# A change to a kernel

A Trainium2 kernel in Tile. Each change is traced through the code before it is run; then its result is given, and at the end why.

## The inputs

From the reference program:

~~~python
D_MODEL = 1024
BATCH = 1
SEQ = 512
DEPTH = 1
N_HEADS = 4
HEAD_DIM = D_MODEL // 8
MIX_W = N_HEADS * HEAD_DIM
N_BRANCH = 3
CHUNK = 64
GLA_RANK = 16
GLA_TAU = 16
CONV_K = 4
D_FF = 4 * D_MODEL
EPS = 1e-6
kernel_name = 'hybrid_mlstm_gla_gdn_block'
_first_inputs = setup_inputs
_narrow_inputs = setup_inputs
~~~

The reference program's inputs, by name, type and shape:

~~~text
x: float32 [1, 512, 1024]
w_in: float32 [1, 1024, 9248]
b_if: float32 [1, 8]
w_gla_lr: float32 [1, 16, 512]
b_gla: float32 [1, 512]
conv_gdn: float32 [1, 4, 1536]
a_log: float32 [1, 4]
dt_bias: float32 [1, 4]
g_norm_mix: float32 [1, 1024]
g_norm_mlp: float32 [1, 1024]
g_head_mlstm: float32 [1, 512]
g_head_gla: float32 [1, 512]
g_head_gdn: float32 [1, 512]
w_up: float32 [1, 3, 512, 1024]
w_out: float32 [1, 1024, 1024]
w_mlp_in: float32 [1, 1024, 4096]
w_mlp_out: float32 [1, 4096, 1024]
g_final: float32 [1024]
~~~

## The kernel

This version passes the check below. Parts that the changes do not touch are left out, as marked.

~~~python
from contextlib import ExitStack
import concourse.bass as bass
import concourse.tile as tile
from concourse import mybir
from concourse._compat import with_exitstack
F32 = mybir.dt.float32
F32R = mybir.dt.float32r
I32 = mybir.dt.int32
U8 = mybir.dt.uint8
AF = mybir.ActivationFunctionType
ALU = mybir.AluOpType
P = 128
D = 1024
S = 512
H = 4
NC = 4
MW = 512
DFF = 4096
EPS = 1e-6
NEG = -1.0e30
NWARM = 9
NSLOT = 44
C_ID, C_M0, C_M1, C_SGN, C_LV, C_N = 0, 128, 256, 384, 385, 449
P_GMIX, P_GMLP, P_GM, P_GL, P_GD, P_BGLA, P_CONV, P_BIAS, P_ALOG, P_N = 0, 8, 16, 20, 24, 28, 32, 80, 81, 82
T_DK, T_DV, T_DQ, T_MQ, T_MK, T_LQ, T_LK, T_GATE = 0, 2, 4, 6, 8, 10, 12, 14
G_DZ, G_MV, G_MO, G_LV, G_LR = 0, 1, 2, 3, 4
SETS = {AF.Exp: (0,), AF.Tanh: (0, 2), AF.Sigmoid: (2,), AF.Ln: (5,), AF.Sqrt: (3,)}
CROSS = 0.15
SLACK = 1.5
STRETCH = 1.0
EVAC = 1.0
LEAVE = 1.5
INORDER = ("w", "mq", "raw", "wh", "wl")
RESERVE = {"s": 6, "m": 1}
MARGIN = {"vector": 1.1, "scalar": 1.05}
WORDS = {"vector": {"copy": "tensor_copy", "mul": "tensor_scalar_mul"}, "scalar": {"copy": "copy", "mul": "mul"}}
class View:
    def __init__(self, t, chain, sh):
        self.t, self.chain, self.sh = t, chain, sh
    shape = property(lambda self: self.sh.shape)
    def __getitem__(self, i):
        return View(self.t, self.chain + (("__getitem__", (i,), {}),), self.sh[i])
    def __getattr__(self, name):
        def call(*a, **k):
            return View(self.t, self.chain + ((name, a, k),), getattr(self.sh, name)(*a, **k))
        return call
    def real(self):
        v = self.t.real
        for name, a, k in self.chain:
            v = getattr(v, name)(*a, **k)
        return v
# ... lines 52 to 72 left out
    def __init__(self, cls, name, dt, n, shape, whole):
        self.cls, self.name, self.dt, self.n, self.shape, self.whole = cls, name, dt, n, shape, whole
        self.real = None
        self.acc = []
        self.ops = []
class Op:
    __slots__ = ("i", "eng", "calls", "cost", "lat", "preds", "succs", "tiles", "main", "fset", "kind", "start", "fin", "lst", "npred", "ready", "new", "tag", "nbytes", "evac", "alts", "soft")
class Graph:
    def __init__(self, nc):
        self.nc = nc
        self.ops = []
        self.main_key = None
        self.open = None
        self.shadow = __import__("concourse.bacc", fromlist=["Bacc"]).Bacc("TRN2", target_bir_lowering=False, num_devices=1)
        self.ntile = 0
        self.gate, self.soft = [], []
        self.tensor, self.vector, self.scalar, self.gpsimd, self.sync = (Eng(self, e) for e in ("tensor", "vector", "scalar", "gpsimd", "sync"))
        self.either = Eng(self, "either")
    def tile(self, cls, shape, dt, name, whole=False):
        n = 1
        for x in shape[1:]:
            n *= x
        self.ntile += 1
        t = Tile_(cls, name, dt, n, list(shape), whole)
        return View(t, (), self.shadow.dram_tensor(f"{name}_{self.ntile}", tuple(shape), dt, kind="Internal").ap())
    def dram(self, name, shape):
        ap = self.nc.dram_tensor(name, shape, F32, kind="Internal").ap()
        t = Tile_(None, name, F32, 0, shape, True)
        t.real = ap
        return View(t, (), ap)
    def after(self, view):
        self.gate = [o for o, w, *_ in view.t.acc if w]
    def follow(self, view):
        self.soft = [o for o, w, *_ in view.t.acc if w]
    def group(self, key):
        g = self
        class G:
            def __enter__(self):
                g.main_key = key
            def __exit__(self, *a):
                g.main_key, g.open = None, None
        return G()
# ... lines 115 to 160 left out
    def cost(self, eng, method, a, k, op):
# ... lines 162 to 168 left out
        if method == "dma_start":
            op.nbytes = 4 * n * np_
            return (0.46 if eng != "gpsimd" else 1.0), 2.0
        if eng == "tensor":
            if method == "transpose":
# ... lines 174 to 231 left out
        def offer(o):
            l = end + 5 - o.cost
            for s in o.succs:
                l = min(l, s.lst - self.edge(o, s) - o.cost)
            o.evac = o.eng != "tensor" and any(t.whole for t in o.tiles)
            if o in pin:
                l = min(l, pin[o])
            elif o.evac:
                l = min(l, max((pin[p] + p.cost for p in o.preds if p in pin), default=1e9) + EVAC)
            heapq.heappush(heap, (-l, -o.i, o))
# ... lines 242 to 260 left out
    def edge(self, p, o):
        if p.kind == "dma":
            return 2.0 + p.nbytes / 190e3 + 0.1
        if p.eng == o.eng:
            return 0.03 if p.eng != "tensor" else 0.0
        if not o.preds[p] and p.eng == "tensor":
            return CROSS
        return p.lat + CROSS - 0.05
    def run(self, mains, caps, horizon, verbose=False):
        ops = self.ops
        free = {"tensor": 0.7, "vector": 0.7, "scalar": 0.7, "gpsimd": 0.7, "sync": 0.7}
        cand = {e: [] for e in free}
        aset = None
# ... lines 274 to 280 left out
        def offer(o):
            for e in o.alts or (o.eng,):
                cand[e].append(o)
# ... lines 284 to 314 left out
        def slots_at(o, new, T):
# ... lines 316 to 321 left out
            for c, n in need.items():
# ... lines 323 to 330 left out
                T = max(T, f[n - have - 1])
            return T
        while done < total:
# ... lines 334 to 337 left out
            for e, fr in free.items():
# ... lines 339 to 349 left out
                for o in pool:
                    T = max(fr, o.ready)
# ... lines 352 to 354 left out
                    if new:
# ... lines 356 to 360 left out
                        if not o.evac:
                            T = max(T, o.lst - h - relax)
                        T = slots_at(o, new, T)
# ... lines 364 to 445 left out
    def emit(self, order, pools, phys):
        nc = self.nc
        for o in order:
            for t in o.tiles:
                if t.real is not None:
                    continue
                if t.cls in phys:
                    pool, tag, shape, kw = phys[t.cls]
                    v = pool.tile(list(shape), t.dt, name=t.name, tag=tag)
# ... lines 455 to 461 left out
                else:
                    t.real = pools["cp"].tile(list(t.shape), t.dt, name=t.name, tag=t.name)
# ... lines 464 to 469 left out
    def __init__(self, g, name):
        self.g, self.name = g, name
    def __getattr__(self, method):
        return lambda *a, **k: self.g.record(self.name, method, a, k)
def plan():
    seq = """warm mv mo dk0 mq1 sc mk0 dq1 dq0 mk1 mq0 dk1 gt01 dv0 gt00 dv1 gt02 lq0 gt03 gt20 up00 up02 lk0 lq1 lv lk1 up03 dz up01
    gt22 gt13 up20 gt12 gt21 up21 lr gt23 up22 up23 gt10 up10 up12 gt11 up11 up13 wo mi00 mi01 mi02 mi03""".split()
    for g in range(1, 8):
        seq += [x if x[0] == "p" else f"mi{g}{x[1]}" for x in "c0 p1 p5 c1 p7 p6 c2 p3 p4 c3 p2".replace("p", f"p{g - 1}").split()]
    seq = {k: i for i, k in enumerate(seq + ["mo7"])}
    size = {"s": (NSLOT, [P, S]), "w": (5, [P, S]), "mq": (4, [P, 256]), "raw": (3, [P, 1024]),
            "wh": (3, [P, 1024]), "wl": (3, [P, 1024]), "uh": (1, [P, 8 * S]), "ul": (1, [P, 8 * S]), "g": (4, [P, 512]), "m": (4, [P, 512])}
    for n, b in ((1, 8), (2, 8), (4, 24), (16, 8), (P, 6)):
        size[f"t{n}"] = (b, [P, n])
    return seq, size, {"s": 60.0}
@with_exitstack
def hybrid_block(ctx, tc, xT, w_cm, w_tm, w_sc, w_up, w_out, w_mi, w_mo, w_lr, prm, cst, g_fin, x_tm, out):
    nc = Graph(tc.nc)
    write_block(nc, xT, w_cm, w_tm, w_sc, w_up, w_out, w_mi, w_mo, w_lr, prm, cst, g_fin, x_tm, out)
    seq, size, horizon = plan()
    order = nc.schedule({k: n for k, (n, _) in size.items()}, seq, horizon)
    pools, phys = {"cp": ctx.enter_context(tc.tile_pool(name="cp", bufs=1))}, {}
    for k, (n, shape) in size.items():
        kw = {"space": bass.MemoryType.PSUM} if k in ("g", "m") else {}
        phys[k] = (ctx.enter_context(tc.tile_pool(name=f"p_{k}", bufs=n, **kw)), k, shape, {})
    with tc.manual_schedule():
        nc.emit(order, pools, phys)
def write_block(nc, xT, w_cm, w_tm, w_sc, w_up, w_out, w_mi, w_mo, w_lr, prm, cst, g_fin, x_tm, out):
    def slot(name, dt=F32, n=S):
        return nc.tile("s", [P, n], dt, name)
    def tmp(name, dt=F32):
        return nc.tile("s", [P, S], dt, name)
    def gps(name):
        return nc.tile("g", [P, 512], F32, name, whole=True)
    def mps(name):
        return nc.tile("m", [P, 512], F32, name, whole=True)
    def small(name, n, dt=F32):
        return nc.tile(f"t{n}", [P, n], dt, name)
    def one(name, shape, dt=F32):
        return nc.tile(name, shape, dt, name)
    def h4(t):
        return t.rearrange("p (a b) -> p a b", a=4)
    def bc(col, n=P):
        return col.unsqueeze(2).broadcast_to([col.shape[0], col.shape[1], n])
    def blk(i, w=P):
        return slice(i * w, (i + 1) * w)
    def mm(o, a, b, start=True, stop=True):
        nc.tensor.matmul(o, a, b, start=start, stop=stop)
    def tr(o, a, idn=None):
        nc.tensor.transpose(o, a, ident if idn is None else idn)
    stage = ["mv"]
    def mm3(ps, ah, al, bh, bl, first, last):
        with nc.group(stage[0]):
            nc.tensor.matmul(ps, al, bh, start=first, stop=False)
            nc.tensor.matmul(ps, ah, bl, start=False, stop=False)
            nc.tensor.matmul(ps, ah, bh, start=False, stop=last)
    def rsqrt(o, v, n):
        i = small("rs_i", n, I32)
        t = small("rs_t", n)
        y = i.bitcast(F32)
        nc.vector.tensor_single_scalar(i, v.bitcast(I32), 1, op=ALU.logical_shift_right)
        nc.vector.tensor_scalar(i, i, -1.0, float(0x5F3759DF), op0=ALU.mult, op1=ALU.add)
        for k in range(3):
            nc.vector.tensor_mul(t, y, y)
            nc.vector.scalar_tensor_tensor(t, t, -0.5, v, op0=ALU.mult, op1=ALU.mult)
            nc.vector.scalar_tensor_tensor(o if k == 2 else y, t, 1.5, y, op0=ALU.add, op1=ALU.mult)
# ... lines 536 to 541 left out
    xh = nc.tile("uh", [P, 8, S], F32R, "xh")
    xl = nc.tile("ul", [P, 8, S], F32R, "xl")
# ... lines 544 to 549 left out
    for i in range(NWARM):
        with nc.group("warm"):
            mm(pmv[3][:, :P], onem, onem)
    def gen_u():
        ss = small("ss", 4)
# ... lines 555 to 568 left out
        for t in range(4):
            mm(prb[:, blk(t)], onem, dg[:, blk(t)])
        rb = slot("rb")
        nc.scalar.copy(rb, prb)
        for k in range(8):
            uf = tmp(f"uf{k}")
            nc.vector.scalar_tensor_tensor(uf, xk[k], pr[:, P_GMIX + k:P_GMIX + k + 1], rb, op0=ALU.mult, op1=ALU.mult)
            nc.either.copy(xh[:, k], uf)
            nc.vector.tensor_sub(xl[:, k], uf, xh[:, k].bitcast(F32))
    def load_w(src, name):
        a, b = src.shape[1], src.shape[2]
        r = nc.tile("raw", [P, a, b], F32, name + "r")
        nc.sync.dma_start(r, src)
        h_ = nc.tile("wh", [P, a, b], F32R, name + "h")
        l_ = nc.tile("wl", [P, a, b], F32R, name + "l")
        nc.either.copy(h_, r)
        nc.vector.tensor_sub(l_, r, h_.bitcast(F32))
        return h_, l_
    def load_w1(src, name, eng=None):
        r = slot(name + "r")
        nc.sync.dma_start(r, src)
        h_, l_ = slot(name + "h", F32R), slot(name + "l", F32R)
        if eng:
            nc.vector.tensor_copy(h_, r)
        else:
            nc.either.copy(h_, r)
        nc.vector.tensor_sub(l_, r, h_.bitcast(F32))
        return h_, l_
    def proj_cm(idx, name, evac):
        stage[0] = name
        for j in range(2):
            wh, wl = load_w(w_cm[2 * idx + j], f"{name}{j}")
            ps = gps(f"{name}p{j}")
            for k in range(8):
                mm3(ps, wh[:, k], wl[:, k], xh[:, k], xl[:, k], k == 0, k == 7)
            evac(j, ps)
# ... lines 605 to 617 left out
    def silu2_to(dst, ps, name):
        sg = tmp(name)
        nc.scalar.activation(sg, ps, AF.Tanh, scale=0.5)
        nc.vector.scalar_tensor_tensor(dst, sg, 1.0, ps, op0=ALU.add, op1=ALU.mult)
    def softplus_(yt, nm):
        e = tmp(nm + "e")
        nc.scalar.activation(e, yt, AF.Abs)
        nc.scalar.activation(e, e, AF.Exp, scale=-1.0)
        ln = tmp(nm + "ln")
        nc.scalar.activation(ln, e, AF.Ln, bias=1.0)
        w = tmp(nm + "w")
        nc.vector.tensor_scalar(w, e, 1.0, -1.0, op0=ALU.add, op1=ALU.add)
        nc.vector.tensor_sub(e, e, w)
        nc.vector.tensor_add(ln, ln, e)
        nc.vector.scalar_tensor_tensor(yt, yt, 0.0, ln, op0=ALU.max, op1=ALU.add)
    def branch_out(tok, gcol, nm, res):
        for h in range(4):
            ps = mps(f"{nm}o{h}")
            for c in range(4):
                tr(ps[:, blk(c)], tok[c][:, blk(h)])
            g = pr[:, gcol + h:gcol + h + 1]
            hh = slot(f"{nm}hh{h}", F32R)
            hl = slot(f"{nm}hl{h}", F32R)
            nc.either.mul(hh, ps, g)
            nc.vector.scalar_tensor_tensor(hl, ps, g, hh.bitcast(F32), op0=ALU.mult, op1=ALU.subtract)
            res.append((hh, hl))
    mv, smo = [None] * 4, [None] * 4
    def mv_evac(t, ps):
        v = one(f"mv{t}", [P, 516]).rearrange("p (h d) -> p h d", h=4)
        nc.gpsimd.memset(v[:, :, P:P + 1], 1.0)
        nc.scalar.copy(v[:, :, :P], h4(ps))
        mv[t] = v
    def smo_evac(t, ps):
        smo[t] = slot(f"smo{t}")
        nc.scalar.activation(smo[t], ps, AF.Sigmoid, scale=rc[:, t:t + 1])
# ... lines 653 to 687 left out
    def hc(i):
        return (cw[:, i] if isinstance(i, int) else i).rearrange("p (h c) -> p h c", h=4)
    NB, BETA, NBE, ENM, EKT, RK, RQ = range(7)
# ... lines 691 to 695 left out
    def gen_scalars():
        nc.scalar.copy(rows[:96], psc[:96])
        nc.vector.tensor_sub(rows[32:64], psc[32:64], rows[32:64].bitcast(F32))
        y = tmp("scy")
# ... lines 700 to 706 left out
        csum = tmp("csum")
        nc.gpsimd.memset(csum, 0.0)
        one = ones.broadcast_to([P, S])
        nc.vector.tensor_tensor_scan(csum[32:36], one[32:36], y[32:36], 0.0, op0=ALU.mult, op1=ALU.add)
# ... lines 711 to 758 left out
        def f(j, ps):
            h = h0 + j
            w = lambda i: pr[:, P_CONV + (which * 4 + h) * 4 + i:P_CONV + (which * 4 + h) * 4 + i + 1]
            a = slot(f"cv{which}{h}")
            nc.either.mul(a, ps, w(3))
            for d in (1, 2, 3):
                nc.vector.scalar_tensor_tensor(a[:, d:], ps[:, :S - d], w(3 - d), a[:, d:], op0=ALU.mult, op1=ALU.add)
            sg = tmp("cvs")
            nc.scalar.activation(sg, a, AF.Tanh, scale=0.5)
            nc.vector.scalar_tensor_tensor(a, sg, 1.0, a, op0=ALU.add, op1=ALU.mult)
            dst[h] = a
        return f
    knh, knT, bvh = [None] * 4, [None] * 4, [None] * 4
    def gen_k(h):
# ... lines 773 to 788 left out
        t = slot(f"knT{h}")
        nc.either.copy(t, pk)
        knT[h] = t
        nc.vector.tensor_mul(h4(k_), h4(k_), bc(cw[:, EKT, blk(h, 4)]))
    def gen_v(h):
        pv = mps(f"pv{h}")
        for c in range(4):
            tr(pv[:, blk(c)], vc[h][:, blk(c)])
        t = slot(f"bv{h}")
        nc.vector.tensor_mul(h4(t), h4(pv), bc(cw[:, BETA, blk(h, 4)]))
        bvh[h] = t
    ub = slot("ub")
    ub4 = ub.rearrange("p (c h t) -> p c h t", c=4, h=4)
    def gen_q(h):
# ... lines 803 to 805 left out
        for u in range(2):
            pg = mps(f"pg{h}{u}")
            for cc in range(2):
                c = u * 2 + cc
                kk = knT[h][:, blk(c)]
                mm(pg[:, cc * 256:cc * 256 + P], kk, qc[h][:, blk(c)])
                mm(pg[:, cc * 256 + P:cc * 256 + 256], kk, kk)
            ev = em[h][u].rearrange("p c a b -> p (c a b)")
            nc.vector.tensor_mul(ev, ev, pg)
    def gen_ub():
        for i in range(4):
            sl = blk(i, 32)
            nc.either.mul(ub4[sl].rearrange("p c h t -> p h c t"), eall[sl, :, :, 1, sl], -1.0)
    def gen_rq():
        ssq = one("ssq", [P, 16])
        for h in range(4):
            pq = mps(f"pqt{h}")
            for c in range(4):
                tr(pq[:, blk(c)], qc[h][:, blk(c)])
            for c in range(4):
                nc.scalar.activation(small("sqk", P), pq[:, blk(c)], AF.Square, accum_out=ssq[:, 4 * h + c:4 * h + c + 1])
        nc.vector.tensor_scalar(ssq, ssq, float(P), 4.0 * float(P) * EPS, op0=ALU.mult, op1=ALU.add)
        rsqrt(cw[:, RQ], ssq, 16)
    dz = [None] * 4
    hdT = []
    def gen_gdn():
        scu = nc.dram("scr_u", (4, 32, 16, 32))
        scx = nc.dram("scr_x", (4, 16, 32, 32))
        Z = one("Z", [64, 32, 32])
        nc.sync.dma_start(scu.rearrange("i s c t -> (i s) (c t)"), ub)
        for i in range(4):
            nc.sync.dma_start(Z[blk(i, 16)], scu[i].rearrange("s c t -> c s t"))
        Zf = Z.rearrange("p a b -> p (a b)")
        tm = one("tmU", [64, 256])
        for s in range(30, 0, -1):
            n = 31 - s
            t_ = tm[:, :s * n].rearrange("p (a b) -> p a b", a=s)
            nc.vector.tensor_mul(t_, Z[:, 0:s, s:s + 1].broadcast_to([64, s, n]), Z[:, s:s + 1, s + 1:].broadcast_to([64, s, n]))
            nc.vector.tensor_add(Z[:, 0:s, s + 1:], Z[:, 0:s, s + 1:], t_)
        nc.gpsimd.memset(Zf[:, ::33], 1.0)
        nc.sync.dma_start(scx.rearrange("i c s t -> (i c) (s t)"), Zf)
        xb = slot("xb")
        for i in range(4):
            nc.sync.dma_start(xb[blk(i, 32)].rearrange("p (c t) -> p c t", c=16), scx[i].rearrange("c s t -> s c t"))
        xb4 = xb.rearrange("p (c h t) -> p c h t", c=4, h=4)
        xn = slot("xn")
        xn4 = xn.rearrange("p (c h t) -> p c h t", c=4, h=4)
        nc.vector.transpose(xn, xb)
        for i in range(4):
            nc.either.copy(eall[blk(i, 32), :, :, 1, blk(i, 32)], xb4[blk(i, 32)].rearrange("p c h t -> p h c t"))
        pY = mps("pY")
        for c in range(4):
            for h in range(4):
                o = blk(c * 4 + h, 32)
                for i in (0, 2):
                    mm(pY[blk(i + 1, 32), o], em[h][c // 2][blk(i, 32), c % 2, 1, blk(i + 1, 32)], xn4[blk(i, 32), c, h, :])
        Yt = slot("Yt")
        for i in (1, 3):
            nc.either.mul(Yt[blk(i, 32)], pY[blk(i, 32)], -1.0)
        pZ = mps("pZ")
        pT = mps("pT")
        for c in range(4):
            for h in range(4):
                o = blk(c * 4 + h, 32)
                e = em[h][c // 2][:, c % 2, 1]
                for i in (0, 2):
                    mm(pZ[blk(i, 32), o], Yt[blk(i + 1, 32), o], e[blk(i + 1, 32), blk(i + 1, 32)])
                mm(pT[32:64, o], e[32:64, 32:64], Yt[32:64, o])
        Tn = [slot(f"Tn{u}").rearrange("p (a t) -> p a t", a=8) for u in range(2)]
        for u in range(2):
            us = blk(u, 256)
            nc.gpsimd.memset(Tn[u][0:32, :, 32:64], 0.0)
            nc.either.copy(Tn[u][0:32, :, 0:32], xn[0:32, us].rearrange("p (a t) -> p a t", a=8))
            nc.either.copy(Tn[u][32:64, :, 32:64], xn[32:64, us].rearrange("p (a t) -> p a t", a=8))
            nc.either.copy(Tn[u][32:64, :, 0:32], pT[32:64, us].rearrange("p (a t) -> p a t", a=8))
        for i in (0, 2):
            z4 = pZ[blk(i, 32)].rearrange("p (c h t) -> p c h t", c=4, h=4)
            nc.either.copy(eall[blk(i, 32), :, :, 1, blk(i + 1, 32)], z4.rearrange("p c h t -> p h c t"))
        for half in range(2):
            pY = mps("pY2")
            for c in range(2):
                for h in range(4):
                    mm(pY[64:128, blk(c * 4 + h, 64)], em[h][half][0:64, c, 1, 64:128], Tn[half][0:64, c * 4 + h, :])
            nc.either.mul(Tn[half][64:128], pY[64:128].rearrange("p (a t) -> p a t", a=8), -1.0)
        for half in range(2):
            pZ = mps("pZ2")
            for c in range(2):
                for h in range(4):
                    mm(pZ[0:64, blk(c * 4 + h, 64)], Tn[half][64:128, c * 4 + h, :], em[h][half][64:128, c, 1, 64:128])
            z4 = pZ[0:64].rearrange("p (c h t) -> p c h t", c=2, h=4)
            nc.either.copy(eall[0:64, :, 2 * half:2 * half + 2, 1, 64:128], z4.rearrange("p c h t -> p h c t"))
        Sst = None
        hd = []
        for c in range(4):
            if c:
                pk = mps(f"pks{c}")
                for h in range(4):
                    mm(pk[:, blk(h)], knT[h][:, blk(c)], Sst[:, blk(h)])
                r_ = slot(f"r{c}")
                for h in range(4):
                    nc.vector.scalar_tensor_tensor(r_[:, blk(h)], pk[:, blk(h)], cw[:, NBE, h * 4 + c:h * 4 + c + 1], bvh[h][:, blk(c)],
                                                   op0=ALU.mult, op1=ALU.add)
                pq = mps(f"pqs{c}")
                for h in range(4):
                    mm(pq[:, blk(h)], qc[h][:, blk(c)], Sst[:, blk(h)])
                oq = tmp(f"oq{c}")
                for h in range(4):
                    nc.either.mul(oq[:, blk(h)], pq[:, blk(h)], eb[:, h * 4 + c:h * 4 + c + 1])
            pn = mps(f"pvn{c}")
            for h in range(4):
                mm(pn[:, blk(h)], em[h][c // 2][:, c % 2, 1], r_[:, blk(h)] if c else bvh[h][:, blk(0)])
            vn = slot(f"vn{c}")
            nc.either.copy(vn, pn)
            if c < 3:
                pu = mps(f"pu{c}")
                for h in range(4):
                    mm(pu[:, blk(h)], knh[h][:, blk(c)], vn[:, blk(h)])
                Sn = slot(f"S{c}")
                if c:
                    for h in range(4):
                        nc.vector.scalar_tensor_tensor(Sn[:, blk(h)], Sst[:, blk(h)], ebl[:, h * 4 + c:h * 4 + c + 1], pu[:, blk(h)],
                                                       op0=ALU.mult, op1=ALU.add)
                else:
                    nc.either.copy(Sn, pu)
                Sst = Sn
            po = mps(f"po{c}")
            for h in range(4):
                mm(po[:, blk(h)], em[h][c // 2][:, c % 2, 0], vn[:, blk(h)])
            o_ = tmp(f"o{c}")
            if c:
                nc.vector.tensor_add(o_, oq, po)
            else:
                nc.either.copy(o_, po)
            ss = small("sso", 4)
            for h in range(4):
                sq = small("sqk", P)
                nc.scalar.activation(sq, o_[:, blk(h)], AF.Square, scale=cw[:, RQ, h * 4 + c:h * 4 + c + 1], accum_out=ss[:, h:h + 1])
            v4 = small("v4", 4)
            nc.vector.tensor_scalar(v4, ss, 4.0 / P, 4.0 * EPS, op0=ALU.mult, op1=ALU.add)
            f4 = small("f4", 4)
            rsqrt(f4, v4, 4)
            nc.vector.tensor_mul(f4, f4, hc(RQ)[:, :, c])
            for h in range(4):
                nc.vector.scalar_tensor_tensor(dz[c][:, blk(h)], o_[:, blk(h)], f4[:, h:h + 1], dz[c][:, blk(h)], op0=ALU.mult, op1=ALU.mult)
            hd.append(dz[c])
        branch_out(hd, P_GD, "hd", hdT)
    for i in range(2):
        proj_cm(T_DK + i, f"dk{i}", conv_evac(1, kc, 2 * i))
        proj_cm(T_DQ + i, f"dq{i}", conv_evac(0, qc, 2 * i))
        proj_cm(T_DV + i, f"dv{i}", conv_evac(2, vc, 2 * i))
    for h in range(4):
        gen_k(h)
        gen_v(h)
        gen_q(h)
    gen_ub()
    gen_rq()
    mq, mk = [None] * 4, [None] * 4
    def keep(dst, h0, nm, scale=None):
        def f(j, ps):
            t = slot(f"{nm}{h0 + j}")
            if scale is None:
                nc.either.copy(t, ps)
            else:
                nc.either.mul(t, ps, scale)
            dst[h0 + j] = t
        return f
    hmT = []
    mss = one("mss", [P, 16])
    def gen_mlstm(h):
        nm = nc.tile("s", [P, S], F32, f"nm{h}")
        nc.sync.dma_start(nm, scr[8 + h].partition_broadcast(P))
        md = nc.tile("s", [P, S], F32, f"md{h}")
        nc.vector.tensor_add(h4(md), h4(nm), cs[:, C_M0:C_M0 + P].rearrange("p (o b) -> p o b", o=1).broadcast_to([P, 4, P]))
        pt = []
        for j in range(4):
            e = nc.tile("w", [P, S], F32, f"me{h}{j}")
            bias = a_c[:, h, j:j + 1]
            nc.scalar.activation(e[:, blk(j)], md[:, blk(j)], AF.Exp, bias=bias)
            if j < 3:
                nc.scalar.activation(e[:, (j + 1) * P:], nm[:, (j + 1) * P:], AF.Exp, bias=bias)
            pq = mps(f"mqk{h}{j}")
            mm(pq[:, j * P:], mk[h][:, blk(j)], mq[h][:, j * P:])
            nc.vector.tensor_mul(e[:, j * P:], e[:, j * P:], pq[:, j * P:])
            pt.append(e)
        for t2 in range(2):
            pn = mps(f"mn{h}{t2}")
            n2 = pn[:, :2 * (P + 1)].rearrange("p (t d) -> p t d", t=2)
            for tt in range(2):
                t = 2 * t2 + tt
                for j in range(t + 1):
                    mm(n2[:, tt], pt[j][:, blk(t)], mv[j][:, h, :], start=(j == 0), stop=(j == t))
            den = n2[:, :, P]
            d2 = small("d2", 2)
            nc.vector.tensor_copy(d2, den)
            nc.vector.scalar_tensor_tensor(d2, d2, -1.0, d2, op0=ALU.mult, op1=ALU.max)
            nc.vector.tensor_max(d2, d2, cw[:, ENM, h * 4 + 2 * t2:h * 4 + 2 * t2 + 2])
            r2 = small("r2", 2)
            nc.vector.reciprocal(r2, d2)
            for tt in range(2):
                t = 2 * t2 + tt
                nc.vector.scalar_tensor_tensor(smo[t][:, blk(h)], n2[:, tt, :P], r2[:, tt:tt + 1], smo[t][:, blk(h)], op0=ALU.mult, op1=ALU.mult)
                nc.scalar.activation(small("sqk", P), smo[t][:, blk(h)], AF.Square, accum_out=mss[:, 4 * t + h:4 * t + h + 1])
    def gen_mfin():
        hm = smo
        nc.vector.tensor_scalar(mss, mss, 1.0 / P, EPS, op0=ALU.mult, op1=ALU.add)
        f16 = small("f16", 16)
        rsqrt(f16, mss, 16)
        for t in range(4):
            nc.vector.tensor_mul(h4(hm[t]), h4(hm[t]), bc(f16[:, blk(t, 4)]))
        branch_out(hm, P_GM, "hm", hmT)
    def dz_evac(t, ps):
        dz[t] = slot(f"dz{t}")
        silu2_to(dz[t], ps, "dzs")
    for i in range(2):
        proj_cm(T_MQ + i, f"mq{i}", keep(mq, 2 * i, "mqs", float(P) ** -0.5))
        proj_cm(T_MK + i, f"mk{i}", keep(mk, 2 * i, "mks"))
    for h in range(4):
        gen_mlstm(h)
    gen_mfin()
    proj_tm(G_DZ, "dz", dz_evac)
    gen_gdn()
    lq, lk, lv, lr = [None] * 4, [None] * 4, [None] * 4, [None] * 4
    lsum = one("lsum", [P, 16])
    elt = one("elt", [P, 16])
    lAT, lqe, lkt = [None] * 4, [None] * 4, [None] * 4
    hlT = []
    cone = slot("cone")
    lrw = slot("lrw", F32R)
    def lmask(i):
        m = cs[:, C_LV + i * 16:C_LV + (i + 1) * 16].bitcast(U8)
        L = 8 >> i
        return m.rearrange("p (o n l) -> p o n l", o=1, l=L).broadcast_to([P, 4, 64 // L, L])
    def gen_gla(h):
        if h == 0:
            lrr = tmp("lrr")
            nc.sync.dma_start(lrr[:96], w_lr)
            nc.scalar.copy(lrw[:96], lrr[:96])
            nc.gpsimd.memset(cone, 1.0)
            nc.gpsimd.memset(h4(cone)[:, :, 0:1], 0.0)
            nc.vector.tensor_sub(lrw[64:96], lrr[64:96], lrw[64:96].bitcast(F32))
        nc.after(lk[h])
        pz = mps(f"pz{h}")
        mm(pz, lrw[:96, blk(h)], rows[:96])
        yb = tmp(f"lb{h}")
        nc.vector.tensor_scalar(yb, pz, pr[:, P_BGLA + h:P_BGLA + h + 1], -1.0, op0=ALU.add, op1=ALU.mult)
        softplus_(yb, "lg")
        b = nc.tile("s", [P, S], F32, f"lbs{h}")
        nc.vector.tensor_tensor_scan(b, cone, yb, 0.0, op0=ALU.mult, op1=ALU.add)
        nc.vector.tensor_scalar_mul(lsum[:, blk(h, 4)], h4(b)[:, :, P - 1], -1.0 / 16.0)
        nc.scalar.activation(elt[:, blk(h, 4)], lsum[:, blk(h, 4)], AF.Exp)
        qe_ = slot(f"lqe{h}")
        nc.scalar.activation(qe_[:, P:], b[:, P:], AF.Exp, scale=-1.0 / 16.0)
        nc.vector.tensor_mul(qe_[:, P:], qe_[:, P:], lq[h][:, P:])
        ke_ = tmp(f"lke{h}")
        for c in range(3):
            nc.scalar.activation(ke_[:, blk(c)], b[:, blk(c)], AF.Exp, scale=1.0 / 16.0, bias=lsum[:, 4 * h + c:4 * h + c + 1])
        nc.vector.tensor_mul(ke_[:, :3 * P], ke_[:, :3 * P], lk[h][:, :3 * P])
        lqe[h] = qe_
        At = slot(f"lAT{h}")
        A4 = h4(At)
        nc.gpsimd.memset(At, 0.0)
        lAT[h] = At
        pk = mps(f"lpk{h}")
        for c in range(3):
            tr(pk[:, blk(c)], ke_[:, blk(c)])
        lkt[h] = slot(f"lkt{h}")
        nc.either.copy(lkt[h][:, :3 * P], pk[:, :3 * P])
        for li_, L in enumerate((64, 32, 16, 8, 4, 2, 1)):
            nb = S // (2 * L)
            b3 = b.rearrange("p (n x) -> p n x", x=2 * L)
            w = nc.tile("w", [P, S], F32, f"lw{h}{L}")
            w3 = w.rearrange("p (n x) -> p n x", x=2 * L)
            k3 = lk[h].rearrange("p (n x) -> p n x", x=2 * L)
            q3 = lq[h].rearrange("p (n x) -> p n x", x=2 * L)
            nc.vector.tensor_sub(w3[:, :, :L + 1], b3[:, :, L:L + 1].broadcast_to([P, nb, L + 1]), b3[:, :, :L + 1])
            if L > 1:
                nc.vector.tensor_sub(w3[:, :, L + 1:], b3[:, :, L + 1:], b3[:, :, L:L + 1].broadcast_to([P, nb, L - 1]))
            nc.scalar.activation(w, w, AF.Exp, scale=-1.0 / 16.0)
            q_ = q3[:, :, L:]
            if L > 1:
                wq = nc.tile("mq", [P, 256], F32, f"lwq{h}{L}").rearrange("p (n l) -> p n l", l=L)
                nc.vector.tensor_mul(wq, w3[:, :, L:], q_)
                q_ = wq
            nc.vector.tensor_mul(w3[:, :, :L + 1], w3[:, :, :L + 1], k3[:, :, :L + 1])
            pl = mps(f"ll{h}{L}")
            p4 = pl[:, :256].rearrange("p (c n l) -> p c n l", c=4, l=L)
            nh = 64 // L
            if L >= 16:
                for c in range(4):
                    for i in range(nh):
                        o = c * P + i * 2 * L
                        mm(p4[i * 2 * L:i * 2 * L + L + 1, c, i], w[:, o:o + L + 1], q_[:, c * nh + i])
                if L == 64:
                    for c in range(4):
                        mm(pl[0:1, 256 + c:257 + c], lk[h][:, c * P:c * P + 1], lq[h][:, c * P:c * P + 1])
                    nc.either.copy(A4[0:1, :, 0:1], pl[0:1, 256:260].unsqueeze(2))
                for i in range(nh):
                    r0 = i * 2 * L
                    nc.either.copy(A4[r0:r0 + L + 1, :, r0 + L:r0 + 2 * L], p4[r0:r0 + L + 1, :, i])
            else:
                for c in range(4):
                    mm(p4[:, c], w[:, blk(c)], q_[:, c * nh:(c + 1) * nh])
                nc.vector.copy_predicated(At.rearrange("p (c n x) -> p c n x", c=4, x=2 * L)[:, :, :, L:], lmask(li_ - 3), p4)
    lss = one("lss", [P, 16])
    def gen_lfin():
        Sst = None
        for c in range(4):
            if c < 3:
                pu = mps(f"lu{c}")
                for h in range(4):
                    mm(pu[:, blk(h)], lkt[h][:, blk(c)], lv[c][:, blk(h)])
                Sn = slot(f"lS{c}")
                if c:
                    for h in range(4):
                        nc.vector.scalar_tensor_tensor(Sn[:, blk(h)], Sst[:, blk(h)], elt[:, h * 4 + c:h * 4 + c + 1], pu[:, blk(h)],
                                                       op0=ALU.mult, op1=ALU.add)
                else:
                    nc.either.copy(Sn, pu)
            po = mps(f"lo{c}")
            for h in range(4):
                mm(po[:, blk(h)], lAT[h][:, blk(c)], lv[c][:, blk(h)], start=True, stop=(c == 0))
                if c:
                    mm(po[:, blk(h)], lqe[h][:, blk(c)], Sst[:, blk(h)], start=False, stop=True)
            Sst = Sn
            for h in range(4):
                nc.scalar.activation(small("sqk", P), po[:, blk(h)], AF.Square, accum_out=lss[:, 4 * c + h:4 * c + h + 1])
            nc.vector.tensor_mul(lr[c], lr[c], po)
        nc.vector.tensor_scalar(lss, lss, 4.0 / P, 4.0 * EPS, op0=ALU.mult, op1=ALU.add)
        f16 = small("f16", 16)
        rsqrt(f16, lss, 16)
        for c in range(4):
            nc.vector.tensor_mul(h4(lr[c]), h4(lr[c]), bc(f16[:, blk(c, 4)]))
        branch_out(lr, P_GL, "hl", hlT)
    yt, yh, yl = [None] * 8, [None] * 8, [None] * 8
    def merge(bi, n, hT, key):
        for dp in range(4):
            sgs = [None, None]
            def gate_evac(j, ps):
                sgs[j] = slot(f"sg{n}{dp}{j}")
                nc.scalar.activation(sgs[j], ps, AF.Tanh, scale=0.5)
            proj_cm(T_GATE + n * 4 + dp, f"gt{n}{dp}", gate_evac)
            stage[0] = f"up{n}{dp}"
            uh, ul = load_w(w_up[n, dp], f"ups{n}{dp}")
            for j in range(2):
                d = dp * 2 + j
                ps = gps(f"upp{n}{d}")
                for k in range(4):
                    mm3(ps, uh[:, k, blk(j)], ul[:, k, blk(j)], hT[k][0], hT[k][1], k == 0, k == 3)
                sg = sgs[j]
                nc.vector.scalar_tensor_tensor(sg, sg, 1.0, ps, op0=ALU.add, op1=ALU.mult)
                if bi == 0:
                    yt[d] = sg
                elif bi == 1:
                    nc.vector.tensor_add(yt[d], yt[d], sg)
                else:
                    nc.vector.tensor_add(yt[d], yt[d], sg)
                    yh[d] = slot(f"yh{d}", F32R)
                    yl[d] = slot(f"yl{d}", F32R)
                    nc.either.mul(yh[d], yt[d], 0.5)
                    nc.vector.scalar_tensor_tensor(yl[d], yt[d], 0.5, yh[d].bitcast(F32), op0=ALU.mult, op1=ALU.subtract)
    merge(0, 0, hmT, "hm")
    def lv_evac(t, ps):
        lv[t] = mv[t].rearrange("p h d -> p (h d)")[:, :S]
        nc.either.copy(lv[t], ps)
    def lr_evac(t, ps):
        lr[t] = slot(f"lr{t}")
        silu2_to(lr[t], ps, "lrs")
    proj_tm(G_LV, "lv", lv_evac)
    for i in range(2):
        proj_cm(T_LQ + i, f"lq{i}", keep(lq, 2 * i, "lqs", float(P) ** -0.5))
        proj_cm(T_LK + i, f"lk{i}", keep(lk, 2 * i, "lks"))
    for h in range(4):
        gen_gla(h)
    merge(1, 2, hdT, "hd")
    proj_tm(G_LR, "lr", lr_evac)
    gen_lfin()
    merge(2, 1, hlT, "hl")
    x2T = [None] * 8
    uh2 = nc.tile("uh", [P, 8, S], F32R, "uh2")
    ul2 = nc.tile("ul", [P, 8, S], F32R, "ul2")
    x2 = [[None, None] for _ in range(4)]
    ss2 = one("ss2", [P, 8])
    r2n = one("r2n", [P, 2])
    r2c = one("r2c", [P, 4])
    def gen_x2():
        for d in range(8):
            if d % 4 == 3:
                hf = d // 4
                for t in range(4):
                    ps = mps(f"x2p{t}{hf}")
                    for j in range(4):
                        tr(ps[:, blk(j)], x2T[4 * hf + j][:, blk(t)])
                    x2[t][hf] = slot(f"x2{t}{hf}")
                    nc.either.copy(x2[t][hf], ps)
                    nc.scalar.activation(tmp("x2sq"), ps, AF.Square, accum_out=ss2[:, 4 * hf + t:4 * hf + t + 1])
        v = small("v4", 4)
        nc.vector.tensor_add(v, ss2[:, :4], ss2[:, 4:])
        nc.vector.tensor_scalar(v, v, 1.0 / D, EPS, op0=ALU.mult, op1=ALU.add)
        nc.vector.reciprocal(r2c, v)
        nc.vector.tensor_scalar_mul(r2n, r2c[:, 2:4], -1.0)
    stage[0] = "wo"
    for d in range(8):
        wh, wl = load_w(w_out[d], f"wo{d}")
        xr = tmp(f"xr{d}")
        nc.sync.dma_start(xr, xT[d])
        ps = gps(f"wop{d}")
        for k in range(8):
            mm3(ps, wh[:, k], wl[:, k], yh[k], yl[k], k == 0, k == 7)
        x2T[d] = slot(f"x2T{d}")
        nc.vector.tensor_add(x2T[d], xr, ps)
        g = pr[:, P_GMLP + d:P_GMLP + d + 1]
        nc.either.mul(uh2[:, d], x2T[d], g)
        nc.vector.scalar_tensor_tensor(ul2[:, d], x2T[d], g, uh2[:, d].bitcast(F32), op0=ALU.mult, op1=ALU.subtract)
    gen_x2()
    NG = 8
    gf = [None, None]
    bw = eall.rearrange("p h c a t -> p (h c a t)")
    bq = [bw[:, blk(i, 1024)].rearrange("p (k n) -> p k n", k=2) for i in range(4)]
    p1, p6 = [mps(f"P1{t}") for t in range(2)], [mps(f"P6{t}") for t in range(2)]
    p5, p7, us = [None, None], [None, None], [None, None]
    def mlp_in(g):
        a = [[slot(f"A{kh}{th}") for th in range(2)] for kh in range(2)]
        for i in range(4):
            stage[0] = f"mi{g}{i}"
            wh, wl = load_w(w_mi[g * 4 + i], f"mi{g}{i}")
            ps = gps(f"mip{g}{i}")
            for k in range(8):
                mm3(ps, wh[:, k], wl[:, k], uh2[:, k], ul2[:, k], k == 0, k == 7)
            rl = tmp("rl")
            nc.scalar.activation(rl, ps, AF.Relu)
            for th in range(2):
                nc.scalar.activation(a[i // 2][th][:, blk(i % 2, 256)], rl[:, blk(th, 256)], AF.Square)
        return a
    def split_a(x, nm):
        h_, l_ = slot(nm + "h", F32R), slot(nm + "l", F32R)
        nc.either.copy(h_, x)
        nc.vector.tensor_sub(l_, x, h_.bitcast(F32))
        return h_, l_
    def split_b(x, nm):
        h_ = nc.tile("wh", [P, 2, 512], F32R, nm + "h")
        l_ = nc.tile("wl", [P, 2, 512], F32R, nm + "l")
        nc.either.copy(h_, x)
        nc.vector.tensor_sub(l_, x, h_.bitcast(F32))
        return h_, l_
    def mlp_out(g, a):
        (a11, a21), (a12, a22) = a
        b11, b12, b21, b22 = bq
        for x, hf, i in ((b11, 0, 0), (b12, 1, 0), (b22, 1, 1), (b21, 0, 1)):
            nc.sync.dma_start(x, w_mo[g, hf, i])
        tail = g == NG - 2
        def product(n, x, y, nm):
            stage[0] = f"p{g}{n}"
            xh_, xl_ = split_a(x, f"a{nm}")
            yh_, yl_ = split_b(y, f"b{g}{nm}")
            out_ = []
            bank = {1: p1, 6: p6, **({2: p1, 3: p6} if tail else {})}.get(n)
            for t in range(2):
                ps = bank[t] if bank else gps(f"pp{g}{n}{t}")
                keepon = bank is not None
                for k in range(2):
                    c = slice(k * 256 + t * P, k * 256 + t * P + P)
                    mm3(ps, xh_[:, c], xl_[:, c], yh_[:, k], yl_[:, k], k == 0 and (g == 0 or n not in (1, 6)), k == 1 and (tail and n in (1, 6) or not keepon))
                out_.append(ps)
            return out_
        product(1, a11, b11, "11")
        if tail:
            for t in range(2):
                us[t] = slot(f"u{t}")
                nc.either.copy(us[t], p1[t])
        s1 = slot("S1")
        nc.vector.tensor_add(s1, a21, a22)
        nc.vector.tensor_sub(b11, b12, b11)
        for t, ps in enumerate(product(5, s1, b11, "S1")):
            if g == 0:
                p5[t] = slot(f"P5{t}")
                nc.either.copy(p5[t], ps)
            else:
                nc.vector.tensor_add(p5[t], p5[t], ps)
        s2 = slot("S2")
        nc.vector.tensor_sub(s2, s1, a11)
        nc.vector.tensor_sub(a21, a11, a21)
        nc.vector.tensor_sub(b12, b22, b12)
        for t, ps in enumerate(product(7, a21, b12, "S3")):
            if g == 0:
                p7[t] = slot(f"P7{t}")
                nc.either.copy(p7[t], ps)
            else:
                nc.vector.tensor_add(p7[t], p7[t], ps)
        nc.vector.tensor_sub(b11, b22, b11)
        product(6, s2, b11, "S2")
        if tail:
            join()
        s4 = slot("S4")
        nc.vector.tensor_sub(s4, a12, s2)
        for t, ps in enumerate(product(3, s4, b22, "S4")):
            if tail:
                break
            nc.vector.scalar_tensor_tensor(x2[t][1], ps, r2c[:, t:t + 1], x2[t][1], op0=ALU.mult, op1=ALU.add)
        nc.vector.tensor_sub(b11, b11, b21)
        for t, ps in enumerate(product(4, a22, b11, "22")):
            nc.vector.scalar_tensor_tensor(x2[2 + t][0], ps, r2n[:, t:t + 1], x2[2 + t][0], op0=ALU.mult, op1=ALU.add)
        for t, ps in enumerate(product(2, a12, b21, "12")):
# ... lines 1308 to 1311 left out
        def add(t, hf, v):
            nc.vector.scalar_tensor_tensor(x2[t][hf], v, r2c[:, t:t + 1], x2[t][hf], op0=ALU.mult, op1=ALU.add)
# ... lines 1314 to 1349 left out
    def square_of(t, o):
        sq = tmp("fsq")[:, :o.shape[-1]]
        nc.scalar.activation(sq, o, AF.Square, accum_out=fss[:, 3 * t + nsq[t]:3 * t + nsq[t] + 1])
        nsq[t] += 1
# ... lines 1354 to 1387 left out
_INS = ['xT', 'w_cm', 'w_tm', 'w_sc', 'w_up', 'w_out', 'w_mi', 'w_mo', 'w_lr', 'prm', 'cst', 'g_fin', 'x_tm']
# ... lines 1389 to 1397 left out
    for n, L in enumerate((8, 4, 2, 1)):
# ... lines 1399 to 1442 left out
def kernel(**inputs):
# ... lines 1444 to 1448 left out
    for name in _INS:
        a = lay[name]
        arrays[f"in_{name}_dram"] = a
        args.append(nc.dram_tensor(f"in_{name}_dram", a.shape, mybir.dt.from_np(a.dtype), kind="ExternalInput").ap())
    o = nc.dram_tensor("out_0_dram", (S, D), F32, kind="ExternalOutput").ap()
# ... lines 1454 to 1458 left out
~~~

## The check

Each version is built for the chip and then run in the instruction-level simulator with its race detector on. The run must end, and the outputs must be finite and agree with the reference within bounds. A version can fail by a data race, a semaphore race, a deadlock, NaN or inf, wrong values, a read of memory that it has not written, or a refusal by the build. The simulator fills memory that was never written with NaN and refuses most reads of bytes that still belong to an earlier tile. Tile gives a tile its slot at its first write; tiles of one tag take their slots in the order in which the code first writes them, while other ready work may be reordered; a deadlock over slots is found when the kernel is built.

## Change 1, to the kernel above

~~~diff
--- before.py
+++ after.py
@@ -1103,8 +1103,11 @@
                     r0 = i * 2 * L
                     nc.either.copy(A4[r0:r0 + L + 1, :, r0 + L:r0 + 2 * L], p4[r0:r0 + L + 1, :, i])
             else:
+                m = 16 // L
                 for c in range(4):
-                    mm(p4[:, c], w[:, blk(c)], q_[:, c * nh:(c + 1) * nh])
+                    for i in range(4):
+                        n0 = c * nh + i * m
+                        mm(p4[blk(i, 32), c, i * m:(i + 1) * m], w[:, blk(4 * c + i, 32)], q_[:, n0:n0 + m])
                 nc.vector.copy_predicated(At.rearrange("p (c n x) -> p c n x", c=4, x=2 * L)[:, :, :, L:], lmask(li_ - 3), p4)
     lss = one("lss", [P, 16])
     def gen_lfin():
~~~

### Trace

1. The diff has one hunk, in `gen_gla`, in the `else` branch (L = 8, 4, 2, 1). One matmul per chunk `c` becomes four, one per 32-partition quadrant `i`. It touches the PSUM tile `pl` (tag "m", one bank, viewed as `p4`), the stationary operand `w` (now 32 columns), the moving operand `q_` (now `m = 16 // L` blocks), and what the unchanged `copy_predicated` finds in `p4`. No new tile, tag or engine appears. The name `m` is local to `gen_gla` and does not clash with the `m` in `lmask`.

2. Shapes. `p4 = pl[:, :256].rearrange("p (c n l) -> p c n l", c=4, l=L)` is [128, 4, 64/L, L], and `nh = 64 // L`.
- L=8: nh=8, m=2.
- L=4: nh=16, m=4.
- L=2: nh=32, m=8.
- L=1: nh=64, m=16.
In each case 4·m = nh and m·L = 16. Each matmul has K=128, M=32 and 16 output columns, and the output has the same shape as the moving operand.

3. Indices by hand, L=8.
- c=0, i=0: out is partitions 0-31, columns 0-15; `w[:, 0:32]`; n0=0, `q_[:, 0:2]`.
- c=0, i=1: partitions 32-63, columns 16-31; `w[:, 32:64]`; n0=2.
- c=2, i=2: partitions 64-95, columns 160-175; `w[:, 320:352]`; n0=20.
- c=3, i=3: partitions 96-127, columns 240-255; `w[:, 480:512]`; n0=30, `q_[:, 30:32]`, with nb=32.
For L=1, c=3, i=3: n0=192+48=240, `q_[:, 240:256]`, with nb=256. Every index is in bounds.

4. Do the computed blocks match the old ones? Block n of chunk c covers positions 2L·n to 2L·n+2L-1. Blocks i·m to (i+1)·m-1 cover positions 32i to 32i+31, the same rows that `blk(4 * c + i, 32)` selects. The diagonal 32×16 pieces therefore equal the old product there. The level's wanted entries pair a key and a query of one 2L-block, so they fall in these pieces. The mask's constants are built in `_consts`, which is partly left out.

5. Are the operands legal? The output is fp32 PSUM starting at partition 0, 32, 64 or 96. The Trainium skill, "TensorE: Matmul & The Clock Gate", states that the column tile follows the output's start partition at those four values and that the row tile follows the inputs' start. Both inputs start at partition 0, so all 16 matmuls share one row tile and differ only in column tile. `w` is fully written before the read: `w3[:, :, :L + 1]` and `w3[:, :, L + 1:]`, then the Exp. `q_` is `wq`, or `lq[h]` for L=1, both written earlier. This place holds.

6. Bank and accumulation bits. `mm` defaults to `start=True, stop=True`. The Trainium skill, "PSUM — Partial Sum Buffer", states that such a matmul clears the written-bits of its bank and quadrants but not the data, that bytes it does not write keep their old contents, and that different column tiles may share a bank. Nothing accumulates here, so the piece for c=1 leaves the data of c=0 intact. Tile still orders the VectorE read after the writes to `pl`.

7. What is read against what is written? The line `nc.vector.copy_predicated(..., lmask(li_ - 3), p4)` names all of `p4` as its source: 128 partitions × 256 columns. Before the change, `mm(p4[:, c], ...)` wrote 128 partitions × 64 columns for each c, which is all 32768 elements. After it, 16 matmuls write 32×16 each, 8192 elements, a quarter. On partitions 0-31 the written columns are 0-15, 64-79, 128-143 and 192-207. Columns 16-63 there are written by no instruction under the name `pl`. No memset of `pl` is printed, and the L ≥ 16 writes go to other tiles.

8. What do those bytes hold? `pl = mps(f"ll{h}{L}")` is a fresh tile in pool "m", which has 4 slots. Before `ll08` come many "m" tiles in `gen_mlstm` and `gen_gla`, among them `pz0 = mps(...)`, which is written over all 128 × 512. The unwritten three quarters therefore belong to an earlier tile or were never written. Does the mask close this? It decides which elements are stored into `At`; the source access pattern still spans them all. The check refuses most reads of bytes that still belong to an earlier tile, and no printed line narrows `p4`. The suspicion stays open, and it is met at the first L=8 level to run, on every schedule.

9. Remaining places. No slot demand changes, since no tile is added. The extra TensorE instructions alter the order chosen by `schedule`, `cost` and `record`, which are partly left out. No waits are removed.

10. Weighing. The indices, values and bank use hold (steps 3-6). The one fault is the read in step 7 of 24576 PSUM elements that `pl` never wrote. It is certain on every schedule. The masked result could be numerically right, but the refusal comes first. A build refusal of the narrow operands is possible but has no support in the printed lines. The forecast is a refused read of another tile's bytes at `copy_predicated`.

Verdict before the run: it reads memory that it has not written, or goes out of bounds (chance of passing: 10 in 100).

### Result

The version read memory that it had not written, or went out of bounds.

~~~text
RuntimeError: Attempt to read data for psum tensor ll08_3768 (id: 157) accessed memory that's potentially conflicting with
  - hdo1_3639 (line 454, id: 150)
  - ll032_3719 (line 454, id: 155)
~~~

## Why change 1 failed

Another version passed the same check. Against the failing version:

~~~diff
--- before.py
+++ after.py
@@ -1029,6 +1029,7 @@
     elt = one("elt", [P, 16])
     lAT, lqe, lkt = [None] * 4, [None] * 4, [None] * 4
     hlT = []
+    zero = slot("zero", n=256)
     cone = slot("cone")
     lrw = slot("lrw", F32R)
     def lmask(i):
@@ -1041,6 +1042,7 @@
             nc.sync.dma_start(lrr[:96], w_lr)
             nc.scalar.copy(lrw[:96], lrr[:96])
             nc.gpsimd.memset(cone, 1.0)
+            nc.gpsimd.memset(zero, 0.0)
             nc.gpsimd.memset(h4(cone)[:, :, 0:1], 0.0)
             nc.vector.tensor_sub(lrw[64:96], lrr[64:96], lrw[64:96].bitcast(F32))
         nc.after(lk[h])
@@ -1103,6 +1105,7 @@
                     r0 = i * 2 * L
                     nc.either.copy(A4[r0:r0 + L + 1, :, r0 + L:r0 + 2 * L], p4[r0:r0 + L + 1, :, i])
             else:
+                nc.scalar.copy(pl[:, :256], zero[:, :256])
                 m = 16 // L
                 for c in range(4):
                     for i in range(4):
~~~

The change splits the L ≤ 8 product into 16 matmuls of 32 partitions × 16 columns, 8192 elements, while the unchanged `copy_predicated(..., lmask(li_ - 3), p4)` still names all of `p4`, 128 × 256 = 32768 elements, as its source. The other 24576 elements are never written under `pl`. The message names `ll08`, the L=8 tile of head 0, with bytes still owned by `hdo1` and `ll032`, earlier tiles of pool "m". It does not name the instruction; `copy_predicated` is the only printed reader of `pl` in that branch. The deciding rule is the check's: most reads of an earlier tile's bytes are refused, and the message shows the mask does not exempt them. In the passing kernel `mm(p4[:, c], ...)` wrote 128 × 64 for each c, covering the whole source.

The repair adds `zero`, its `memset`, and `nc.scalar.copy(pl[:, :256], zero[:, :256])`, which writes every element first. The `start=True` matmuls overwrite their pieces and, by the Trainium skill, "PSUM — Partial Sum Buffer", leave unwritten bytes intact. The copy supplies only an owner: if the mask selects just the diagonal pieces, stale data would be discarded on a chip and only the checker objects. The mask comes from `cs`, whose values are not printed, and a chip was not run, so this is likely, not settled.

The trace in hindsight. The forecast was right. Steps 7 and 8 decided it: 8192 of 32768 elements written, the full `p4` read, and the first L=8 tile, `ll08`, named by the message. Step 4 rested on mask constants that are not printed, and step 9 on the partly left-out `schedule`, `cost` and `record`. The result settles step 8's doubts: the mask does not spare the read, and the bytes belonged to earlier tiles, `hdo1` and `ll032`, not the example `pz0`. The build accepted the narrow operands, closing the doubt in step 10, and the passing version keeps the same matmuls, which supports steps 3 to 6 in the simulator.

To carry over. When a matmul into a PSUM tile is narrowed to sub-blocks, count the elements written against the full source pattern of every later reader of that tile; a mask on `copy_predicated` does not shrink what the check counts as read.
